# Tail of the mixture-of-experts phase: loading of the last down-projection piece, and TensorE's waits and warm-up in the last item's down projection

A Trainium2 kernel in raw Bass, reviewed for correctness before it was run.

## The reference

~~~python
import math
import jax, jax.numpy as jnp
from jax import lax
import numpy as np
D_MODEL = 1024
BATCH = 1
SEQ = 256
DEPTH = 1
N_META = 16
S5_GROUP = 16
S5_GROUPS = 32
S5_WIDTH = S5_GROUP * S5_GROUPS
S5_STATE = 64
DT_MIN = 0.001
DT_MAX = 0.1
HG_HEADS = 4
HG_HEAD_DIM = 128
HG_WIDTH = HG_HEADS * HG_HEAD_DIM
CHUNK = 64
N_BRANCH = 2
IN_WIDTH = S5_WIDTH + 4 * HG_WIDTH + N_BRANCH * D_MODEL
IN_SPLITS = (S5_WIDTH, S5_WIDTH + HG_WIDTH, S5_WIDTH + 2 * HG_WIDTH,
             S5_WIDTH + 3 * HG_WIDTH, S5_WIDTH + 4 * HG_WIDTH)
N_EXPERTS = 32
TOP_K = 4
D_EXPERT = D_MODEL
SWIGLU_ALPHA = 1.702
SWIGLU_LIMIT = 7.0
MOE_BLOCK = 256
EPS = 1e-6
kernel_name = "hybrid_s5_hgrn2_moe_meta"
def rmsnorm(x, gain):
    x32 = x.astype(jnp.float32)
    y = x32 * lax.rsqrt(jnp.mean(x32 * x32, axis=-1, keepdims=True) + EPS)
    return (y * gain.astype(jnp.float32)).astype(x.dtype)
def s5_mixer(u, lam_re, lam_im, log_dt, b_re, b_im, c_re, c_im, d_skip, w_glu):
    f32 = jnp.float32
    bsz, seq_len, _ = u.shape
    u32 = u.astype(f32).reshape(bsz, seq_len, S5_GROUPS, S5_GROUP)
    lam = lax.complex(lam_re.astype(f32), lam_im.astype(f32))
    dt = jnp.exp(log_dt.astype(f32))[:, None]
    lam_bar = jnp.exp(lam * dt)
    b_mat = lax.complex(b_re.astype(f32), b_im.astype(f32))
    b_bar = ((lam_bar - 1.0) / lam)[:, :, None] * b_mat
    bu = jnp.einsum('gph,blgh->blgp', b_bar, u32.astype(jnp.complex64))
    a = jnp.broadcast_to(lam_bar, bu.shape)
    def combine(left, right):
        a_l, b_l = left
        a_r, b_r = right
        return a_r * a_l, a_r * b_l + b_r
    _, states = lax.associative_scan(combine, (a, bu), axis=1)
    c_mat = lax.complex(c_re.astype(f32), c_im.astype(f32))
    y = jnp.real(jnp.einsum('ghp,blgp->blgh', c_mat, states)) + d_skip.astype(f32) * u32
    y = jax.nn.gelu(y.reshape(bsz, seq_len, S5_WIDTH))
    return y * jax.nn.sigmoid(y @ w_glu.astype(f32))
def hgrn2_mixer(q, fpre, v, g, lb, gn_gain):
    f32 = jnp.float32
    bsz, seq_len, _ = q.shape
    f = lb + (1.0 - lb) * jax.nn.sigmoid(fpre.astype(f32))
    logf = jnp.log(f)
    k = 1.0 - f
    q = jax.nn.silu(q.astype(f32))
    v = v.astype(f32)
    pad = CHUNK - N_META
    def to_chunks(t):
        t = jnp.pad(t, ((0, 0), (pad, 0), (0, 0)))
        n_chunks = t.shape[1] // CHUNK
        t = t.reshape(bsz, n_chunks, CHUNK, HG_HEADS, HG_HEAD_DIM)
        return t.transpose(1, 0, 3, 2, 4)
    qc, kc, vc, lc = to_chunks(q), to_chunks(k), to_chunks(v), to_chunks(logf)
    bc = jnp.cumsum(lc, axis=3)
    causal = jnp.tril(jnp.ones((CHUNK, CHUNK), dtype=bool))[:, :, None]
    def step(state, inp):
        qi, ki, vi, bi = inp
        diff = bi[:, :, :, None, :] - bi[:, :, None, :, :]
        decay = jnp.exp(jnp.where(causal, diff, -jnp.inf))
        scores = jnp.einsum('bhid,bhjd,bhijd->bhij', qi, ki, decay)
        o = scores @ vi + jnp.einsum('bhid,bhde->bhie', qi * jnp.exp(bi), state)
        b_last = bi[:, :, -1:, :]
        state = (jnp.exp(b_last[:, :, 0, :, None]) * state
                 + jnp.einsum('bhjd,bhje->bhde', ki * jnp.exp(b_last - bi), vi))
        return state, o
    s0 = jnp.zeros((bsz, HG_HEADS, HG_HEAD_DIM, HG_HEAD_DIM), f32)
    _, o = lax.scan(step, s0, (qc, kc, vc, bc))
    o = o.transpose(1, 0, 3, 2, 4).reshape(bsz, -1, HG_HEADS, HG_HEAD_DIM)[:, pad:]
    o = o * lax.rsqrt(jnp.mean(o * o, axis=-1, keepdims=True) + EPS)
    o = o.reshape(bsz, seq_len, HG_WIDTH) * gn_gain.astype(f32)
    return o * jax.nn.silu(g.astype(f32))
def moe(xn, w_router, b_router, w_gate_up, b_gate_up, w_down, b_down):
    f32 = jnp.float32
    bsz, seq_len, d = xn.shape
    tokens = xn.reshape(-1, d)
    n_tok = tokens.shape[0]
    logits = (tokens @ w_router + b_router).astype(f32)
    top_logits, top_idx = lax.top_k(logits, TOP_K)
    top_w = jax.nn.softmax(top_logits, axis=-1)
    n_assign = n_tok * TOP_K
    flat_e = top_idx.reshape(-1).astype(jnp.int32)
    flat_tok = jnp.repeat(jnp.arange(n_tok, dtype=jnp.int32), TOP_K)
    flat_w = top_w.reshape(-1)
    order = jnp.argsort(flat_e)
    sorted_e = flat_e[order]
    counts = jnp.bincount(flat_e, length=N_EXPERTS).astype(jnp.int32)
    padded = (counts + MOE_BLOCK - 1) // MOE_BLOCK * MOE_BLOCK
    padded_end = jnp.cumsum(padded)
    padded_start = padded_end - padded
    start = jnp.cumsum(counts) - counts
    rank = jnp.arange(n_assign, dtype=jnp.int32) - start[sorted_e]
    dest = padded_start[sorted_e] + rank
    n_blocks = -(-n_assign // MOE_BLOCK) + N_EXPERTS
    n_rows = n_blocks * MOE_BLOCK
    row_tok = jnp.full((n_rows,), n_tok, dtype=jnp.int32).at[dest].set(flat_tok[order])
    row_w = jnp.zeros((n_rows,), f32).at[dest].set(flat_w[order])
    block_start = jnp.arange(n_blocks, dtype=jnp.int32) * MOE_BLOCK
    block_e = jnp.minimum(jnp.searchsorted(padded_end, block_start, side='right'), N_EXPERTS - 1)
    tokens_pad = jnp.concatenate([tokens, jnp.zeros((1, d), tokens.dtype)], axis=0)
    x_rows = tokens_pad[row_tok].reshape(n_blocks, MOE_BLOCK, d)
    def expert_block(args):
        xb, e = args
        gu = xb @ w_gate_up[e] + b_gate_up[e]
        gate = jnp.minimum(gu[:, ::2], SWIGLU_LIMIT)
        up = jnp.clip(gu[:, 1::2], -SWIGLU_LIMIT, SWIGLU_LIMIT)
        glu = gate * jax.nn.sigmoid(gate * SWIGLU_ALPHA)
        return ((up + 1.0) * glu) @ w_down[e] + b_down[e]
    y_rows = lax.map(expert_block, (x_rows, block_e)).reshape(n_rows, d)
    y = jax.ops.segment_sum(y_rows * row_w[:, None].astype(y_rows.dtype), row_tok,
                            num_segments=n_tok + 1)[:n_tok]
    return y.reshape(bsz, seq_len, d).astype(xn.dtype)
def setup_inputs(seed: int = 0) -> dict:
    key = jax.random.key(seed)
    ks = jax.random.split(key, 32)
    f32 = jnp.float32
    nrm = lambda k, shape, scale: jax.random.normal(k, shape, f32) * scale
    L_ = DEPTH
    x = jax.random.normal(ks[0], (BATCH, SEQ, D_MODEL), f32)
    meta_tokens = nrm(ks[1], (N_META, D_MODEL), 1.0)
    norm1_gain = 1.0 + nrm(ks[2], (L_, D_MODEL), 0.02)
    w_in = nrm(ks[3], (L_, D_MODEL, IN_WIDTH), D_MODEL ** -0.5)
    s5_lambda_re = -0.5 * jnp.exp(nrm(ks[4], (L_, S5_GROUPS, S5_STATE), 0.01))
    s5_lambda_im = (jnp.pi * jnp.arange(S5_STATE, dtype=f32))[None, None, :] + nrm(ks[5], (L_, S5_GROUPS, S5_STATE), 0.01)
    s5_log_dt = jax.random.uniform(ks[6], (L_, S5_GROUPS), f32, math.log(DT_MIN), math.log(DT_MAX))
    s5_b_re = nrm(ks[7], (L_, S5_GROUPS, S5_STATE, S5_GROUP), (2 * S5_GROUP) ** -0.5)
    s5_b_im = nrm(ks[8], (L_, S5_GROUPS, S5_STATE, S5_GROUP), (2 * S5_GROUP) ** -0.5)
    s5_c_re = nrm(ks[9], (L_, S5_GROUPS, S5_GROUP, S5_STATE), (2 * S5_STATE) ** -0.5)
    s5_c_im = nrm(ks[10], (L_, S5_GROUPS, S5_GROUP, S5_STATE), (2 * S5_STATE) ** -0.5)
    s5_d = nrm(ks[11], (L_, S5_GROUPS, S5_GROUP), 1.0)
    s5_w_glu = nrm(ks[12], (L_, S5_WIDTH, S5_WIDTH), S5_WIDTH ** -0.5)
    hgrn_lb_logits = nrm(ks[13], (L_ + 1, HG_WIDTH), 0.1)
    hgrn_norm_gain = 1.0 + nrm(ks[14], (L_, HG_WIDTH), 0.02)
    w_branch_s5 = nrm(ks[15], (L_, S5_WIDTH, D_MODEL), S5_WIDTH ** -0.5)
    w_branch_hgrn = nrm(ks[16], (L_, HG_WIDTH, D_MODEL), HG_WIDTH ** -0.5)
    w_out = nrm(ks[17], (L_, D_MODEL, D_MODEL), D_MODEL ** -0.5)
    norm2_gain = 1.0 + nrm(ks[18], (L_, D_MODEL), 0.02)
    w_router = nrm(ks[19], (L_, D_MODEL, N_EXPERTS), D_MODEL ** -0.5)
    b_router = nrm(ks[20], (L_, N_EXPERTS), 0.01)
    w_gate_up = nrm(ks[21], (L_, N_EXPERTS, D_MODEL, 2 * D_EXPERT), D_MODEL ** -0.5)
    b_gate_up = nrm(ks[22], (L_, N_EXPERTS, 2 * D_EXPERT), 0.01)
    w_down = nrm(ks[23], (L_, N_EXPERTS, D_EXPERT, D_MODEL), D_EXPERT ** -0.5)
    b_down = nrm(ks[24], (L_, N_EXPERTS, D_MODEL), 0.01)
    final_norm_gain = 1.0 + nrm(ks[25], (D_MODEL,), 0.02)
    return {"x": x, "meta_tokens": meta_tokens, "norm1_gain": norm1_gain, "w_in": w_in,
            "s5_lambda_re": s5_lambda_re, "s5_lambda_im": s5_lambda_im, "s5_log_dt": s5_log_dt,
            "s5_b_re": s5_b_re, "s5_b_im": s5_b_im, "s5_c_re": s5_c_re, "s5_c_im": s5_c_im,
            "s5_d": s5_d, "s5_w_glu": s5_w_glu, "hgrn_lb_logits": hgrn_lb_logits,
            "hgrn_norm_gain": hgrn_norm_gain, "w_branch_s5": w_branch_s5, "w_branch_hgrn": w_branch_hgrn,
            "w_out": w_out, "norm2_gain": norm2_gain, "w_router": w_router, "b_router": b_router,
            "w_gate_up": w_gate_up, "b_gate_up": b_gate_up, "w_down": w_down, "b_down": b_down,
            "final_norm_gain": final_norm_gain}
def reference(x, meta_tokens, norm1_gain, w_in, s5_lambda_re, s5_lambda_im, s5_log_dt,
              s5_b_re, s5_b_im, s5_c_re, s5_c_im, s5_d, s5_w_glu, hgrn_lb_logits,
              hgrn_norm_gain, w_branch_s5, w_branch_hgrn, w_out, norm2_gain, w_router, b_router,
              w_gate_up, b_gate_up, w_down, b_down, final_norm_gain):
    f32 = jnp.float32
    bsz = x.shape[0]
    meta = jnp.broadcast_to(meta_tokens[None].astype(x.dtype), (bsz, N_META, D_MODEL))
    h = jnp.concatenate([meta, x], axis=1)
    lower_bounds = jnp.cumsum(jax.nn.softmax(hgrn_lb_logits.astype(f32), axis=0), axis=0)
    for l in range(DEPTH):
        xn = rmsnorm(h, norm1_gain[l])
        proj = xn @ w_in[l]
        u, q, fpre, v, og, gates = jnp.split(proj, IN_SPLITS, axis=-1)
        y_s5 = s5_mixer(u, s5_lambda_re[l], s5_lambda_im[l], s5_log_dt[l], s5_b_re[l], s5_b_im[l],
                        s5_c_re[l], s5_c_im[l], s5_d[l], s5_w_glu[l])
        y_hg = hgrn2_mixer(q, fpre, v, og, lower_bounds[l], hgrn_norm_gain[l])
        gate_s5, gate_hg = jnp.split(jax.nn.sigmoid(gates.astype(f32)), N_BRANCH, axis=-1)
        merged = (gate_s5 * (y_s5 @ w_branch_s5[l].astype(f32))
                  + gate_hg * (y_hg @ w_branch_hgrn[l].astype(f32)))
        h = h + merged.astype(h.dtype) @ w_out[l]
        h = h + moe(rmsnorm(h, norm2_gain[l]), w_router[l], b_router[l], w_gate_up[l],
                    b_gate_up[l], w_down[l], b_down[l])
    y = rmsnorm(h, final_norm_gain)[:, N_META:]
    return y
_drawn_inputs = setup_inputs
def setup_inputs(seed=0):
    import zlib
    import numpy as np
    out = dict(_drawn_inputs(seed))
    spreads = {}
    factors = {'s5_lambda_re': 200.0,
     'hgrn_lb_logits': 3.065,
     'hgrn_norm_gain': 2.841,
     'b_gate_up': 8.0,
     'b_down': 8.0,
     'final_norm_gain': 21.922,
     's5_lambda_im': 27.776,
     's5_log_dt': 31.496,
     's5_b_re': 34.928,
     's5_b_im': 52.752,
     's5_c_re': 27.056,
     's5_c_im': 25.032}
    for name, (base, spread) in spreads.items():
        noise = np.random.default_rng([zlib.crc32(name.encode()), seed]).standard_normal(out[name].shape)
        drawn = base * np.exp(spread * noise) if base else spread * noise
        out[name] = __import__('jax').numpy.asarray(drawn.astype(out[name].dtype))
    for name, factor in factors.items():
        out[name] = (out[name] * factor).astype(out[name].dtype)
    return out
~~~

## The kernel before

This version passed the check below.

Parts that the change does not touch are left out, as marked.

~~~python
from contextlib import ExitStack
import numpy as np
import concourse.bass as bass
from concourse import mybir
F32 = mybir.dt.float32
I32 = mybir.dt.int32
U32 = mybir.dt.uint32
BF16 = mybir.dt.bfloat16
ALU = mybir.AluOpType
ACT = mybir.ActivationFunctionType
AX = mybir.AxisListType.X
P = 128
META, SEQ = 16, 256
TOK = META + SEQ
D = 1024
KD = D // P
W5 = 512
KW = W5 // P
HEADS = 4
STATES = 32 * 64
ST = STATES // P
TT = SEQ // P
E = 32
TOPK = 4
SLOTS = 64
EXTRA = 20
ITEMS = E + EXTRA
UP, DOWN = 4, 2
PIECES = UP + DOWN
PC = 4096
PLACES = 10
HEAD, ROUND = 2, 5
HOME = [4, 5, 2, 3, 8, 9, 6, 7, 0, 1]
RING = 8
EPS = 1e-6
LIMIT = 7.0
LEVELS = [64, 32, 16, 8, 4, 2, 1]
MAGIC = 1.5 * 2.0 ** 23
TWO_PI = 6.2831850
GELU_C = 2 * 0.7978845608028654
C_ID, C_TRI, C_MASK = 0, P, 2 * P
C_T = C_MASK + len(LEVELS) * 64
C_IE = C_T + TOK
C_IS = C_IE + E
C_GC = C_IS + SLOTS
C_GB = C_GC + 4
C_PI = C_GB + 2
C_SEL = C_PI + 1
C_ALL = C_SEL + META
# ... lines 50 to 69 left out
def build(nc, a, out):
    with ExitStack() as ctx:
        def sb(name, shape, dt=F32):
            return ctx.enter_context(nc.sbuf_tensor(name, shape, dt))
        def sem(name):
            return ctx.enter_context(nc.semaphore(name))
        ringf = sb("ring", [P, RING * PC])
        cst = sb("cst", [P, C_ALL])
        x = sb("x", [P, TT, D])
# ... lines 79 to 88 left out
        def at(t, lo, *dims):
            n = int(np.prod(dims))
            v = t[:, lo:lo + n]
            if len(dims) == 1:
                return v
            names = "abcd"[:len(dims)]
            return v.rearrange("p (%s) -> p %s" % (" ".join(names), " ".join(names)),
                               **{k: d for k, d in zip(names, dims)})
        gatesf, w_mix = mixed[:, 0:2 * KD * SEQ], mixed[:, 2 * KD * SEQ:14336]
        gates = gatesf.rearrange("p (a b) -> p a b", a=2 * KD)
        BEYOND = 6144
        def home(place, n=1):
            if HOME[place] < RING:
                return ringf[:, HOME[place] * PC:(HOME[place] + n) * PC]
            lo = BEYOND + (HOME[place] - RING) * PC
            return mixed[:, lo:lo + n * PC]
        prow = early[0:24, 0:P]
        grow1 = early[0:8, P:2 * P]
        grow = early[0:2, 2 * P:6 * P]
        SPLIT = 3 * E
# ... lines 109 to 114 left out
        iota_s = cst[:, C_IS:C_IS + SLOTS]
        L0 = 6 * PC
        xnT = at(ringf, L0, KD, TOK)
        uT = at(ringf, L0 + 2176, KW, TOK)
        v_m = ringf[0:META, L0 + 3264:L0 + 3264 + W5]
        L1 = 7 * PC
        v_a = at(ringf, L1, TT, W5)
        ogT = at(ringf, L1 + 1024, KW, SEQ)
        blk = at(ringf, L1 + 2048, 4, 4, P)
        win = [at(ringf, s * 4096, KD, 512) for s in range(2)]
        qT = at(ringf, 2 * PC, KW, SEQ)
        kT = at(ringf, 2 * PC + 1024, KW, TOK)
        bT = at(ringf, 2 * PC + 2112, KW, TOK)
        xmn = ringf[0:META, 2 * PC:2 * PC + D]
        xm = ringf[0:META, 2 * PC + 1024:2 * PC + 1024 + D]
        s5r = at(ringf[0:ST], 2 * PC + 2112, 8, P)
        s5w = at(ringf, 2 * PC + 3136, 9, ST)
        B0 = 3 * PC
        NT = TOK
        work = [at(ringf, B0 + i * NT, NT) for i in range(17)]
# ... lines 135 to 166 left out
        kc = at(ringf, M0 + 10768, 1024)
        dec = [at(ringf, M0 + 4672, 1024), at(ringf, 2 * PC + 3072, 1024)]
        tmpl = at(rout, 512, 8, 64)
        khTm = rout[0:META, 0:W5]
# ... lines 171 to 194 left out
        ohb = cst[0:SPLIT, C_MASK + 640:C_MASK + 640 + SLOTS // 2].bitcast(BF16)
        fgain = ringf[:, HOME[2] * PC:HOME[2] * PC + D]
        gain1, gain2, gain_x = pcol[:, 0:8], pcol[:, 8:16], pcol[:, 32:40]
        banks = [ctx.enter_context(nc.psum_tensor(f"ps{2 * i}", [P, 1024], F32)) for i in range(4)]
        ps = [banks[i // 2][:, 512 * (i % 2):512 * (i % 2) + 512] for i in range(8)]
        lg, ex, mask = ([rout[:, 64 * j + 32 * t:64 * j + 32 * t + E] for t in range(TT)] for j in range(3))
        mx = [rout[:, 320 + 8 * t:328 + 8 * t] for t in range(TT)]
        nmx = [rout[:, 336 + t:337 + t] for t in range(TT)]
        den = [rout[:, 338 + t:339 + t] for t in range(TT)]
        ixf = [rout[:, 340 + 4 * t:344 + 4 * t] for t in range(TT)]
        cnt, cx, first = (rout[0:E, 348 + j:349 + j] for j in range(3))
        neg = rout[0:E, 352:352 + P]
        oh = rout[0:E, 480:480 + ITEMS + 2]
        oh_up = [rout[E * g:E * (g + 1), 480:480 + ITEMS + 2] for g in range(1, 4)]
        oh_all = rout[:, 480:480 + ITEMS + 2]
        ohc = rout[0:E, 534:534 + EXTRA]
        j3 = rout[0:E, 576:576 + 3 * EXTRA]
        half = rout[0:1, 636:638]
        slT = rout[0:E, 640:640 + SEQ]
        wtT = rout[0:E, 896:896 + SEQ]
        islot = at(rout, 1152, TT, ITEMS + 2)
        iwt = at(rout, 1264, TT, ITEMS + 2)
        slot, wt = ([table[:, t, 0:E] for t in range(TT)] for table in (islot, iwt))
        s = {}
        for n in """consts xload0 xload1 meta rows ident_in gain1_in gain1_turned gain1_ready s5rows bload cload glu_w branch5_w branchh_w out_w expert_rows
                    router_w router_b lastgain win0 win0_rest win1 out_stored
                    ones_set u_moved xs_ready turned_x xnT_ready turned_m
                    rows_turned s5rows_turned s5cols_ready s5r_exp s5r_ang s5r_sin s5r_v
                    bz_ready b_turned b_laid c_turned c_laid
                    proj proj_free bu bu_free ph rounded sines xs5 ysum
                    gelu_in gelu_sig g5_ready glu_mm glu_sig q_sig og_sig logf
                    kq_ready kc_ready og_gated c_ready decay_in decay_out level_in level_mm level_used diag_mm
                    eb_out kh_in kh_exp kh_ready kh_turned khT_ready st_mm st1_ready stot_ready
                    qe_ready o_mm o2_ready ms_mm yh_ready y5_ready gate_sig br_mm mrg_ready wo_mm
                    x2_ready logit_mm logits_in exped mask_ready
                    rank_mm slot_ready tr_mm cnt_ready start_mm oh_ready item_mm idx_ready
                    rms_out pcol_in inv_m xm_ready ohb_used mixed sum_turned sumT_ready wrt_ready inv_ready count_ready og_used first_picks
                    pick_ready gathered xg_ready gate_in gate_sg h_done
                    ct_mm ct_ready ysl_ready comb0 comb1 piece_used w_last xgs_ready xg_turned
                    grow_in down_bias
                    acol dch ach w_gate w_up ohb_ready h_turned hT_ready w_pickw var_in root_out bias_rounded bias_left bias_ready""".split():
            s[n] = sem(n)
        landed = [sem(f"landed{i}") for i in range(PLACES)]
        x_d = a["x"].rearrange("b (t p) d -> p (b t) d", p=P)
        win_d = a["w_in"].rearrange("l (k p) n -> p (l k) n", p=P)
        gu_d = a["w_gate_up"].rearrange("l e (i p u j) n -> p (l e i) u (j n)", i=UP // 2, p=P, u=2)
        gu2_d = a["w_gate_up"].rearrange("l e (i p j) n -> p (l e i) (j n)", i=UP // 2, p=P)
        dn_d = a["w_down"].rearrange("l e (p i q) n -> p (l e) i (q n)", i=DOWN, p=P)
        dn2_d = a["w_down"].rearrange("l e (p q) n -> p (l e) (q n)", p=P)
        GROUPS = [0, 2, 1, 3, 4, 5, 6, 7, 8]
        NG = len(GROUPS)
        V_GROUP = 3
        SUM_PARTS = (NG, 0)
        PROJ = [(n, m) for n in range(NG) for m in range(3 if GROUPS[n] == V_GROUP else 4)]
        PROJ.insert(PROJ.index((V_GROUP + 1, 1)), SUM_PARTS)
        LOOP_TILES = [(3, 1), (2, 1), (2, 1), (1, 2), (2, 1), (2, 1), (2, 1), (2, 0)]
        def load_piece(q, e, r, i=None):
            i, place = r % PIECES if i is None else i, r % PLACES
            if i < UP:
                q.dma_start(home(place).rearrange("p (a n) -> p a n", a=1), gu_d[:, bass.ds(e * (UP // 2) + i // 2, 1), i % 2, :])\
                    .then_inc(landed[place], 16)
            else:
                q.dma_start(home(place).rearrange("p (a n) -> p a n", a=1), dn_d[:, bass.ds(e, 1), i - UP, :])\
                    .then_inc(landed[place], 16)
        def load_pair(q, e, r):
            i, place = r % PIECES, r % PLACES
            src = gu2_d[:, bass.ds(e * (UP // 2) + i // 2, 1), :] if i < UP else dn2_d[:, bass.ds(e, 1), :]
            q.dma_start(home(place, 2).rearrange("p (a n) -> p a n", a=1), src).then_inc(landed[place], 16)
        ALONE = PLACES + ROUND * PIECES
        LAST_ALONE = ALONE - UP - PIECES
        BEFORE_LAST = HEAD + ROUND - 2
        LAST_SLOTS = [(j, i) for j in range(2) for i in range(UP)] + [(j, UP + i) for j in range(2) for i in range(DOWN)]
        def slot_of(m, i, last):
            if last and m >= BEFORE_LAST:
                return BEFORE_LAST * PIECES + LAST_SLOTS.index((m - BEFORE_LAST, i))
            return m * PIECES + i
        def in_pair(r):
            return r % (ROUND * PIECES) // 2 != PLACES // 2
        def landing(r, q, last):
            turns = 16 * (r // PLACES + 1)
            if q is None:
                return turns
            if r % 2 == 0:
                return q * (16 * ROUND * PIECES // PLACES) + turns
            if in_pair(r) and not (last and r >= LAST_ALONE):
                return None
            once_more = 16 * (ALONE // PLACES) + 16
            if r % PLACES != 1:
                return once_more
            return q * 16 + once_more + (16 if last and r > LAST_ALONE + PLACES else 0)
        block = ctx.enter_context(nc.Block())
        @block.sync
        def _(sp):
            for t in range(TT):
                sp.dma_start(x[:, t, :], x_d[:, t, :]).then_inc(s["xload%d" % t], 16)
            for n in range(NG):
# ... lines 291 to 306 left out
                    for g in range(3):
                        sp.dma_start(bias_in[E * g:E * (g + 1), :], a["b_gate_up"].rearrange("l e n -> (l e) n")).then_inc(s["expert_rows"], 16)
                if n == 4:
                    sp.dma_start(w_b5, a["w_branch_s5"].rearrange("l (k p) n -> p (l k) n", p=P)).then_inc(s["branch5_w"], 16)
                if n == 5:
                    sp.dma_start(w_bh, a["w_branch_hgrn"].rearrange("l (k p) n -> p (l k) n", p=P)).then_inc(s["branchh_w"], 16)
            sp.wait_ge(s["proj"], len(PROJ))
            sp.dma_start(w_out, a["w_out"].rearrange("l (k p) n -> p (l k) n", p=P)).then_inc(s["out_w"], 16)
            sp.wait_ge(s["o_mm"], 1)
            for r in (0, 1, 2):
                load_piece(sp, 0, r)
            sp.wait_ge(s["og_used"], 1)
            load_piece(sp, 1, 7)
            sp.wait_ge(s["yh_ready"], 2)
            sp.wait_ge(s["br_mm"], 8)
            for r in (3, 4):
                load_piece(sp, 0, r)
            sp.wait_ge(s["br_mm"], 16)
            sp.dma_start(wrt, a["w_router"].rearrange("l (k p) n -> p (l k) n", p=P)).then_inc(s["router_w"], 16)
            sp.dma_start(brt, a["b_router"].to_broadcast([P, E])).then_inc(s["router_b"], 16)
            load_piece(sp, 0, 5)
            sp.wait_ge(s["ysl_ready"], 1)
            for h in range(2):
                sp.dma_start(ysl[SLOTS * h:SLOTS * h + E, :],
                             a["b_down"].rearrange("l e n -> (l e) n")[:, 512 * h:512 * h + 512]).then_inc(s["down_bias"], 16)
            sp.wait_ge(s["wo_mm"], 5)
            for r in (6, 8, 9):
                load_piece(sp, 1, r)
            for r in range(PLACES, PLACES + ROUND * PIECES):
                sp.wait_ge(s["piece_used"], r - PLACES + 1)
                load_piece(sp, r // PIECES, r)
            sp.wait_ge(s["idx_ready"], 1)
            rounds = sp.value_load(idx[0:1, ITEMS + 2:ITEMS + 3], min_val=(E - HEAD) // ROUND, max_val=(ITEMS - HEAD) // ROUND)
            def load_last_two(q):
                for n, (j, i) in enumerate(LAST_SLOTS):
                    r = BEFORE_LAST * PIECES + n
                    if i in (0, UP):
                        e = sp.value_load(idx[0:1, bass.ds(q * ROUND + BEFORE_LAST + j, 1)], min_val=0, max_val=E - 1)
                    sp.wait_ge(s["piece_used"], q * (ROUND * PIECES) + (r - PLACES + 1))
                    load_piece(sp, e, r, i)
            def load_more(q, lo, hi, last=False):
                e = None
                for r in range(lo, hi):
                    if e is None or r % PIECES == 0:
                        e = sp.value_load(idx[0:1, bass.ds(q * ROUND + r // PIECES, 1)], min_val=0, max_val=E - 1)
                    if not in_pair(r) or (last and r >= LAST_ALONE):
                        sp.wait_ge(s["piece_used"], q * (ROUND * PIECES) + (r - PLACES + 1))
                        load_piece(sp, e, r)
                    elif r % 2 == 0:
                        sp.wait_ge(s["piece_used"], q * (ROUND * PIECES) + (r - PLACES + 2))
                        load_pair(sp, e, r)
            last_round = sp.value_load(idx[0:1, ITEMS + 3:ITEMS + 4], min_val=(E - HEAD) // ROUND - 1, max_val=(ITEMS - HEAD) // ROUND - 1)
            with sp.Fori(1, last_round) as q:
                load_more(q, PLACES, ALONE)
            load_more(last_round, PLACES, BEFORE_LAST * PIECES, True)
            load_last_two(last_round)
            sp.wait_ge(s["piece_used"], rounds * (ROUND * PIECES) + (HEAD * PIECES - PLACES + 1))
            sp.dma_start(fgain, a["final_norm_gain"].rearrange("(o n) -> o n", o=1).to_broadcast([P, D])).then_inc(s["lastgain"], 16)
            for t in range(TT):
                for b in range(2):
                    hs = slice(512 * b, 512 * b + 512)
                    sp.wait_ge(s["w_last"], 2 * t + b + 1)
                    sp.dma_start(out.rearrange("b (t p) d -> p (b t) d", p=P)[:, t, hs], x2[:, t, hs]).then_inc(s["out_stored"], 16)
            sp.wait_ge(s["out_stored"], 16 * 2 * TT)
        @block.gpsimd
        def _(pool):
            nc.gpsimd.memset(ones[:, :], 1.0).then_inc(s["ones_set"], 1)
            pr = lambda n, k: a[n].rearrange("l (k p) -> (l k) p", p=P)
            pool.dma_start(xm[:, :], a["meta_tokens"]).then_inc(s["meta"], 16)
            pool.dma_start(prow[0:8, :], pr("norm2_gain", 8)).then_inc(s["rows"], 16)
            pool.dma_start(prow[8:16, :], pr("hgrn_lb_logits", 8)).then_inc(s["rows"], 16)
            pool.dma_start(prow[16:20, :], pr("hgrn_norm_gain", 4)).then_inc(s["rows"], 16)
            pool.dma_start(grow, a["norm2_gain"].rearrange("l (i c) -> (l i) c", c=4 * P)).then_inc(s["grow_in"], 16)
            pool.dma_start(prow[20:24, :], a["s5_d"].rearrange("l (k g) h -> (l k) (g h)", k=4)).then_inc(s["rows"], 16)
            for m in range(KW):
                pool.wait_ge(s["proj_free"], m + 1)
                if m:
                    pool.wait_ge(s["u_moved"], 32 * m)
                for h in range(2):
# ... lines 386 to 388 left out
            pool.wait_ge(s["gain1_turned"], 1)
            nc.gpsimd.tensor_copy(bias_parts, bias_in).then_inc(s["bias_rounded"], 1)
            pool.wait_ge(s["bias_rounded"], 1)
            nc.gpsimd.tensor_tensor(out=bias_in, in0=bias_in, in1=bias_parts, op=ALU.subtract).then_inc(s["bias_left"], 1)
            pool.wait_ge(s["bias_left"], 1)
            nc.gpsimd.tensor_copy(bias_parts[E:2 * E, :], bias_in[E:2 * E, :])
            nc.gpsimd.tensor_copy(bias_parts[2 * E:3 * E, :], bias_in[2 * E:3 * E, :]).then_inc(s["bias_rounded"], 1)
            pool.wait_ge(s["bias_rounded"], 2)
            nc.gpsimd.tensor_tensor(out=bias_in[2 * E:3 * E, :], in0=bias_in[2 * E:3 * E, :], in1=bias_parts[2 * E:3 * E, :], op=ALU.subtract)\
                .then_inc(s["bias_left"], 1)
            pool.wait_ge(s["bias_left"], 2)
            nc.gpsimd.tensor_copy(bias_parts[2 * E:3 * E, :], bias_in[2 * E:3 * E, :]).then_inc(s["bias_ready"], 1)
        @block.scalar
        def _(act):
            n_ach = [0]
            def link(ins):
                n_ach[0] += 1
                ins.then_inc(s["ach"], 1)
                act.wait_ge(s["ach"], n_ach[0])
            def f(o, i, fn, **k):
                return nc.scalar.activation(o, i, fn, **k)
# ... lines 410 to 414 left out
            def root(n, v):
                act.wait_ge(s["var_in"], n)
                f(v, v, ACT.Sqrt).then_inc(s["root_out"], 1)
            def mean_root(v, n):
                return f(v, v, ACT.Sqrt, scale=1.0 / D, bias=zero_c[0:n, 2:3])
            nc.scalar.preload_act_table(ACT.Sqrt)
            act.wait_ge(s["var_in"], 1)
            mean_root(small[:, 4:5], P).then_inc(s["root_out"], 1)
            act.wait_ge(s["xload1"], 16)
            link(f(xsq[1], x[:, 1, :], ACT.Square, accum_out=small[:, 5:6]))
            mean_root(small[:, 5:6], P).then_inc(s["root_out"], 1)
            act.wait_ge(s["meta"], 16)
            link(f(xmn, xm[:, :], ACT.Square, accum_out=small[0:META, 8:9]))
            mean_root(small[0:META, 8:9], META).then_inc(s["root_out"], 1)
            act.wait_ge(s["s5rows"], 48)
            f(s5r[:, 2, :].rearrange("p (g n) -> p g n", g=2), small[0:ST, 0:2].unsqueeze(2).to_broadcast([ST, 2, 64]), ACT.Exp)\
# ... lines 431 to 466 left out
            def next_proj(n=1):
                for _ in range(n):
                    if len(dsts) == KD:
                        act.wait_ge(s["bias_ready"], 1)
                    d = dsts.pop(0)
                    proj_copy(*d) if isinstance(d, tuple) else proj_copy(d)
# ... lines 473 to 486 left out
            for i in range(ST):
# ... lines 488 to 498 left out
                if i == 0:
# ... lines 500 to 502 left out
                    last.then_inc(s["c_laid"], 1)
                if i % 2 == 1 and i < ST - 1:
                    next_proj(before - 1)
                if i == ST - 2:
                    act.wait_ge(s["acol"], 1)
                    link(f(small[:, 20:24], small[:, 16:20], ACT.Sigmoid, scale=-1.0))
                    f(small[:, 24:28], small[:, 20:24], ACT.Identity, scale=-1.0, bias=ones[:, 0:1])
# ... lines 510 to 544 left out
            while dsts:
                next_proj()
            act.wait_ge(s["proj_free"], len(PROJ))
            for b in range(4):
                f(gates[:, 4 * b:4 * b + 4, :], gates[:, 4 * b:4 * b + 4, :], ACT.Sigmoid).then_inc(s["gate_sig"], 1)
# ... lines 550 to 605 left out
            nc.scalar.preload_act_table(ACT.Sqrt)
            act.wait_ge(s["piece_used"], last_item * PIECES + UP)
            f(ysl, ps[2][:, :], ACT.Copy).then_inc(s["ysl_ready"], 1)
            combine_parts(n_items)
            act.wait_ge(s["piece_used"], n_items * PIECES)
            f(ysl, ps[2][:, :], ACT.Copy).then_inc(s["ysl_ready"], 1)
            for t in range(TT):
                act.wait_ge(s[("comb0", "comb1")[t]], n_items + 1)
                link(f(squares, banks[3 - t][:, :], ACT.Square, accum_out=small[:, 40 + t:41 + t]))
                f(small[:, 40 + t:41 + t], small[:, 40 + t:41 + t], ACT.Sqrt, scale=1.0 / D, bias=zero_c[:, 2:3])\
                    .then_inc(s["root_out"], 1)
        @block.tensor
        def _(pe):
            def mm(o, l, r, start, stop):
                return nc.tensor.matmul(o, l, r, start=start, stop=stop, skip_group_check=True)
            def tr(o, i, n=P):
                return nc.tensor.transpose(o, i, ident[0:n, 0:n])
            def keep_warm(n, bank=2):
                for _ in range(n):
                    mm(ps[bank][:, 0:P], ones[:, :], ones[:, :], True, True)
# ... lines 626 to 780 left out
            for h in range(HEADS):
                hs = slice(h * P, (h + 1) * P)
                last = mm(ps[7][:, hs], khT[:, h, :], v_a[:, 0, hs], h == 0, h == 3)
            last.then_inc(s["st_mm"], 1)
# ... lines 785 to 796 left out
            def branch(br, m):
                w, y = ((w_b5, y5), (w_bh, yh))[br]
                b, j = m // 2, m % 2
                for k in range(KW):
                    last = mm(ps[4 * br + b][:, j * SEQ:(j + 1) * SEQ], w[:, k, m * P:(m + 1) * P], y[:, k, :],
                              k == 0 and j == 0, k == KW - 1)
                last.then_inc(s["br_mm"], 1)
            pe.wait_ge(s["branch5_w"], 16)
            pe.wait_ge(s["y5_ready"], 1)
            pe.wait_ge(s["proj_free"], len(PROJ))
            pe.wait_ge(s["level_used"], 7)
            branch(0, 0)
# ... lines 809 to 818 left out
            def times_w_out(t, lo, hi, bank):
                for k in range(KD):
                    if t == 0 and lo == 0 and k % 2 == 0:
                        pe.wait_ge(s["mrg_ready"], k // 2 + 1)
                    last = mm(ps[bank][:, 0:hi - lo], mrg[:, k, t * P:(t + 1) * P], w_out[:, k, lo:hi], k == 0, k == KD - 1)
# ... lines 824 to 865 left out
            gather_part(0)
            pe.wait_ge(s["bias_ready"], 1)
            pe.wait_ge(s["ohb_ready"], 1)
            add_bias(0)
            add_bias(1).then_inc(s["ohb_used"], 1)
            keep_warm(2)
            pe.wait_ge(s["mask_ready"], 2)
            mm(ps[5][:, 64:64 + E], tri, mask[1], True, False)
# ... lines 874 to 915 left out
            def turn_last(w1, bank=0):
                pe.wait_ge(s["w_pickw"], w1)
                for t in range(TT):
                    last = tr(ps[bank][:, t * P:(t + 1) * P], pickw[:, t, :, :].rearrange("p a b -> p (a b)"))
                last.then_inc(s["ct_mm"], 1)
            def add_last(w, first=False):
                pe.wait_ge(s["ct_ready"], w + 1)
                pe.wait_ge(s["ysl_ready"], w + 1)
                for t, sm in ((0, "comb0"), (1, "comb1")):
                    for b in range(2):
                        hs = slice(SLOTS * b, SLOTS * (b + 1))
                        last = mm(ps[(6, 4)[t] + b][:, :], ctr[hs, t * P:(t + 1) * P], ysl[hs, :], first, True)
                    last.then_inc(s[sm], 1)
            turn_gathered(0, 7)
            def add_tokens(t, b):
                mm(ps[(6, 4)[t] + b][:, :], ident, x[:, t, 512 * b:512 * b + 512], False, True)
            def landed_piece(m, i, q, last):
                r = slot_of(m, i, last)
                count = landing(r, q, last)
                if count is not None:
                    pe.wait_ge(landed[r % PLACES], count)
                return home(r % PLACES)
            def gate_up(m, w, q=None, last=False):
                pe.wait_ge(s["xg_ready"], w + 1)
                if m > 0:
                    pe.wait_ge(s["ohb_ready"], w + 1)
                    pe.wait_ge(s["ct_ready"], w + 1)
                    add_bias(0)
                    add_bias(1).then_inc(s["ohb_used"], 1)
                for i in range(UP):
                    piece = landed_piece(m, i, q, last).rearrange("p (j b c h x) -> p j b h c x", j=2, b=2, h=2, x=8)
                    for j in range(2):
                        for b in range(2):
                            for h in range(2):
                                end = mm(ps[b][SLOTS * h:SLOTS * (h + 1), :], xgT[:, i % 2, j, i // 2, :], piece[:, j, b, h, :, :],
                                         False, i == UP - 1 and j == 1)
                    end.then_inc(s["piece_used"], 1)
                    if q is None and i == 1 and m >= HEAD + ROUND - 4:
                        add_tokens((m - 3) // 2, (m - 3) % 2)
                    if m == 1 and i == 0:
                        first_of_further()
                    if m == 1 and i == 2:
                        slots_in_rows()
                    if q is None and m == 2 and i == 0:
                        further_items()
            def turn_h(w):
                pe.wait_ge(s["h_done"], w + 1)
                for c in range(4):
                    end = tr(ps[3][:, c * P:(c + 1) * P], up.rearrange("p (c q) -> p q c", q=4)[:, c, :])
                end.then_inc(s["h_turned"], 1)
            def down(m, w, q=None, last=False):
                pe.wait_ge(s["hT_ready"], w + 1)
                for i in range(DOWN):
                    piece = landed_piece(m, UP + i, q, last)
                    for c in range(4):
                        for h in range(2):
                            end = mm(ps[2][SLOTS * h:SLOTS * (h + 1), :], hT[:, c, i, :],
                                     piece[:, c * D + 512 * h:c * D + 512 * h + 512], i == 0 and c == 0, i == DOWN - 1 and c == 3)
                    end.then_inc(s["piece_used"], 1)
            def item(m, q=None, last=False):
                w = m if q is None else pe.snap(q * ROUND + m)
                on = (lambda v: v) if q is None else pe.snap
                gate_up(m, w, q, last)
                gather(on(w + 1), 2)
                if m == 0:
                    turn_last(1, 3)
                    pe.wait_ge(s["down_bias"], 32)
                add_last(w, m == 0)
                turn_h(w)
                turn_gathered(on(w + 1), 1)
                turn_last(on(w + 2))
                down(m, w, q, last)
            def last_two(q):
                w0 = pe.snap(q * ROUND + BEFORE_LAST)
                w1 = pe.snap(q * ROUND + BEFORE_LAST + 1)
                gate_up(BEFORE_LAST, w0, q, True)
                gather(w1, 2)
                add_last(w0)
                turn_h(w0)
                turn_gathered(w1, 1)
                turn_last(pe.snap(w0 + 2))
                gate_up(BEFORE_LAST + 1, w1, q, True)
                down(BEFORE_LAST, w0, q, True)
                turn_h(w1)
                add_last(w1)
                turn_last(pe.snap(w1 + 2))
                down(BEFORE_LAST + 1, w1, q, True)
            for m in range(HEAD + ROUND):
                item(m)
            pe.wait_ge(s["count_ready"], 1)
            n_rounds = pe.value_load(idx[0:1, ITEMS + 2:ITEMS + 3], min_val=(E - HEAD) // ROUND, max_val=(ITEMS - HEAD) // ROUND)
            last_round = pe.value_load(idx[0:1, ITEMS + 3:ITEMS + 4], min_val=(E - HEAD) // ROUND - 1, max_val=(ITEMS - HEAD) // ROUND - 1)
            with pe.Fori(1, last_round) as q:
                for m in range(HEAD, HEAD + ROUND):
                    item(m, q)
            for m in range(HEAD, BEFORE_LAST):
                item(m, last_round, True)
            last_two(last_round)
            add_last(n_rounds * ROUND + HEAD)
        @block.vector
        def _(dve):
            n_dch = [0]
            V = nc.vector
            def link(ins):
                n_dch[0] += 1
                ins.then_inc(s["dch"], 1)
                dve.wait_ge(s["dch"], n_dch[0])
            def tt(o, i0, i1, op):
                return V.tensor_tensor(out=o, in0=i0, in1=i1, op=op)
# ... lines 1025 to 1030 left out
            MU, AD, SU = ALU.mult, ALU.add, ALU.subtract
# ... lines 1032 to 1035 left out
            def scaled(n, v, inv, dst, src):
                dve.wait_ge(s["root_out"], n)
                link(V.reciprocal(inv, v))
                return ts(dst, src, inv, None, MU)
# ... lines 1040 to 1043 left out
            dve.wait_ge(s["xload0"], 16)
            V.tensor_tensor_reduce(xsq[0], x[:, 0, :], x[:, 0, :], 1.0, 0.0, MU, AD, small[:, 4:5]).then_inc(s["var_in"], 1)
            scaled(1, small[:, 4:5], small[:, 6:7], xs[0], x[:, 0, :]).then_inc(s["xs_ready"], 1)
            dve.wait_ge(s["gain1_turned"], 1)
# ... lines 1048 to 1057 left out
            C = lambda j: s5w[:, j, :]
# ... lines 1059 to 1095 left out
            def mark(ins):
                n_dch[0] += 1
                ins.then_inc(s["dch"], 1)
                return n_dch[0]
            def after(n):
                dve.wait_ge(s["dch"], n)
            def fraction(i):
                dve.wait_ge(s["ph"], i + 1)
# ... lines 1104 to 1123 left out
            dve.wait_ge(s["pcol_in"], 1)
            tt(small[:, 16:20], pcol[:, 20:24], pcol[:, 16:20], SU).then_inc(s["acol"], 1)
            dve.wait_ge(s["b_turned"], 1)
            for c in range(2):
                last = V.tensor_copy(blk[:, c, :, :], ps[2 + c][:, :].rearrange("p (a n) -> p a n", a=4))
            last.then_inc(s["b_laid"], 1)
            fraction(1)
            z = slice(META, TOK)
            for i in range(ST):
                re, im = ps[2 + 2 * (i % 2)][:, 0:TOK], ps[3 + 2 * (i % 2)][:, 0:TOK]
# ... lines 1134 to 1157 left out
                if i == 0:
                    dve.wait_ge(s["c_turned"], 1)
                if i >= 8 and i % 4 == 0:
                    dve.wait_ge(s["ysum"], i // 4 - 1)
                after(n02)
# ... lines 1163 to 1304 left out
            def expert_of(w):
                return V.tensor_copy(ohb, oh_all[0:SPLIT, bass.ds(w, 1)].to_broadcast([SPLIT, SLOTS]))
            expert_of(0).then_inc(s["ohb_ready"], 1)
            def add_mixers(n, t, lo, hi, bank):
                dve.wait_ge(s["wo_mm"], n)
                tt(x[:, t, lo:hi], ps[bank][:, 0:hi - lo], x[:, t, lo:hi], AD).then_inc(s["mixed"], 1)
            def second_norm(t):
                link(V.tensor_tensor_reduce(x2[:, t, :], x[:, t, :], x[:, t, :], 1.0, 0.0, MU, AD, small[:, 32 + t:33 + t]))
                ts(small[:, 32 + t:33 + t], small[:, 32 + t:33 + t], 1.0 / D, EPS, MU, AD).then_inc(s["var_in"], 1)
            def inverse(t):
                dve.wait_ge(s["root_out"], 4 + t)
                V.reciprocal(small[:, 34 + t:35 + t], small[:, 32 + t:33 + t]).then_inc(s["inv_ready"], 1)
            def chosen(t):
# ... lines 1318 to 1385 left out
            for t in range(TT):
                last = V.tensor_copy(pickw[:, t, :, 0:E], wt[t].unsqueeze(1).to_broadcast([P, 2, E]))
            last.then_inc(s["w_pickw"], 1)
            def weights_of(w):
                dve.wait_ge(s["ct_mm"], w + 1)
                for t in range(TT):
                    for h in range(2):
                        last = ts(pickw[:, t, h, :], iota_s, islot[:, t, bass.ds(w, 1)], iwt[:, t, bass.ds(w, 1)],
                                  ALU.is_equal, MU)
                last.then_inc(s["w_pickw"], 1)
            def one_item(w, more=True):
                if more:
                    picks(w + 1).then_inc(s["pick_ready"], 1)
                dve.wait_ge(s["piece_used"], w * PIECES + (UP if more else UP - DOWN))
                pair = [ps[b][:, :].rearrange("p (f g) -> p g f", g=2) for b in range(2)]
                for b in range(2):
                    last = ts(gt[:, 256 * b:256 * (b + 1)], pair[b][:, 0, :], LIMIT, None, ALU.min)
                last.then_inc(s["gate_in"], 1)
                for b in range(2):
                    last = ts(up[:, 256 * b:256 * (b + 1)], pair[b][:, 1, :], LIMIT, -LIMIT, ALU.min, ALU.max)
                last.then_inc(s["w_gate"], 1)
                dve.wait_ge(s["w_gate"], w + 1)
                stt(up, up, 1.0, gt, AD, MU).then_inc(s["w_up"], 1)
                dve.wait_ge(s["w_up"], w + 1)
                dve.wait_ge(s["gate_sg"], w + 1)
                tt(up, up, sgm, MU).then_inc(s["h_done"], 1)
                weights_of(w)
                dve.wait_ge(s["h_turned"], w + 1)
                V.tensor_copy(hT, ps[3][:, :].rearrange("p (a b c) -> p a b c", a=4, b=2)).then_inc(s["hT_ready"], 1)
                if more:
                    take_gathered(w + 1, 1)
                if more:
                    dve.wait_ge(s["ohb_used"], w + 1)
                    expert_of(w + 1).then_inc(s["ohb_ready"], 1)
            one_item(0)
            dve.wait_ge(s["start_mm"], 1)
# ... lines 1422 to 1428 left out
            ts(idx[0:1, ITEMS + 4:ITEMS + 5], half[:, 0:1], float(ROUND), float(E - 2), MU, AD)
            ts(idx[0:1, ITEMS:ITEMS + 1], half[:, 0:1], float(ROUND), float(E), MU, AD).then_inc(s["count_ready"], 1)
            js, ja, jb = (j3[:, EXTRA * k:EXTRA * (k + 1)] for k in range(3))
            link(ts(js, iota_e[0:E, 0:EXTRA], first, None, SU))
# ... lines 1433 to 1456 left out
            for t in range(TT):
                dve.wait_ge(s["root_out"], 6 + t)
                link(V.reciprocal(small[:, 42 + t:43 + t], small[:, 40 + t:41 + t]))
                for b in range(2):
                    hs = slice(512 * b, 512 * b + 512)
                    stt(x2[:, t, hs], ps[(6, 4)[t] + b], small[:, 42 + t:43 + t], fgain[:, hs], MU, MU).then_inc(s["w_last"], 1)
_INS = ["x", "meta_tokens", "norm1_gain", "w_in", "s5_lambda_re", "s5_lambda_im", "s5_log_dt", "s5_b_re",
# ... lines 1464 to 1466 left out
def kernel(**inputs):
# ... lines 1468 to 1473 left out
    for n, v in arrays.items():
        feeds[f"in_{n}"] = v
        views[n] = nc.dram_tensor(f"in_{n}", v.shape, mybir.dt.from_np(v.dtype), kind="ExternalInput").ap()
    out = nc.dram_tensor("out_0", (1, SEQ, D), F32, kind="ExternalOutput").ap()
# ... lines 1478 to 1481 left out
~~~

## The change

The end of the kernel waits on the last weight piece from HBM, so the change shortens that exposed wait. The final down piece is loaded as two DMAs of half the columns each. The first reports on the place's usual `landed` semaphore and the second on a new `last_half`, so TensorE can start on the first two column blocks while the rest is still arriving. In the last item, three small throwaway matmuls into bank 0 run before each down piece, to keep the PE clock warm while TensorE waits for the weights.

~~~diff
--- before.py
+++ after.py
@@ -231,9 +231,9 @@
                     rms_out pcol_in inv_m xm_ready ohb_used mixed sum_turned sumT_ready wrt_ready inv_ready count_ready og_used first_picks
                     pick_ready gathered xg_ready gate_in gate_sg h_done
                     ct_mm ct_ready ysl_ready comb0 comb1 piece_used w_last xgs_ready xg_turned
                     grow_in down_bias
-                    acol dch ach w_gate w_up ohb_ready h_turned hT_ready w_pickw var_in root_out bias_rounded bias_left bias_ready""".split():
+                    acol dch ach w_gate w_up ohb_ready h_turned hT_ready w_pickw var_in root_out last_half bias_rounded bias_left bias_ready""".split():
             s[n] = sem(n)
         landed = [sem(f"landed{i}") for i in range(PLACES)]
         x_d = a["x"].rearrange("b (t p) d -> p (b t) d", p=P)
         win_d = a["w_in"].rearrange("l (k p) n -> p (l k) n", p=P)
@@ -342,9 +342,15 @@
                     r = BEFORE_LAST * PIECES + n
                     if i in (0, UP):
                         e = sp.value_load(idx[0:1, bass.ds(q * ROUND + BEFORE_LAST + j, 1)], min_val=0, max_val=E - 1)
                     sp.wait_ge(s["piece_used"], q * (ROUND * PIECES) + (r - PLACES + 1))
-                    load_piece(sp, e, r, i)
+                    if n + 1 < len(LAST_SLOTS):
+                        load_piece(sp, e, r, i)
+                        continue
+                    for half, landing_of in ((0, landed[r % PLACES]), (1, s["last_half"])):
+                        cols = slice(PC // 2 * half, PC // 2 * (half + 1))
+                        sp.dma_start(home(r % PLACES)[:, cols].rearrange("p (a n) -> p a n", a=1), dn_d[:, bass.ds(e, 1), i - UP, cols])\
+                            .then_inc(landing_of, 16)
             def load_more(q, lo, hi, last=False):
                 e = None
                 for r in range(lo, hi):
                     if e is None or r % PIECES == 0:
@@ -965,10 +971,14 @@
                 end.then_inc(s["h_turned"], 1)
             def down(m, w, q=None, last=False):
                 pe.wait_ge(s["hT_ready"], w + 1)
                 for i in range(DOWN):
+                    if last and m > BEFORE_LAST:
+                        keep_warm(3, 0)
                     piece = landed_piece(m, UP + i, q, last)
                     for c in range(4):
+                        if last and m > BEFORE_LAST and i == DOWN - 1 and c == 2:
+                            pe.wait_ge(s["last_half"], 16)
                         for h in range(2):
                             end = mm(ps[2][SLOTS * h:SLOTS * (h + 1), :], hT[:, c, i, :],
                                      piece[:, c * D + 512 * h:c * D + 512 * h + 512], i == 0 and c == 0, i == DOWN - 1 and c == 3)
                     end.then_inc(s["piece_used"], 1)
~~~

## The check

The check is the build for the chip, then a run in the instruction-level simulator with its race detector on. The run must end, and the outputs must be finite and agree with the reference within bounds. The ways it can end:

A. it passes
B. a data race: two accesses to the same memory (SBUF, PSUM or DRAM) that nothing orders, a PSUM bank conflict among them
C. a semaphore race: a wait that different increments can meet, or an increment or clear that is not ordered with a wait and can change what the wait sees
D. deadlock or hang: instructions wait on each other for ever, whether the build finds the cycle, the simulator stops, or the run times out
E. NaN or inf turns up in an output or on the way
F. wrong values: finite, but they differ from the reference by more than the check allows
G. a read of memory that was never written or still holds another tile's data, or an access out of bounds
H. the build refuses the kernel: no space, an operand or instruction that the hardware rules do not allow, or a check of the builder such as low-precision accumulation
I. the chip stops the program with an error

## The review, before the run

**Split DMA.** The last slot is n = 11, so r = 5·6 + 11 = 41, place 1, `HOME[1]` = 5, inside `ringf`. `cols` is 0:2048 and then 2048:4096. Source and destination are both [128, 1, 2048], and i − UP = 1 is in range. The reuse wait on `piece_used` still stands before both DMAs. Safe. The name `half` is local to `load_last_two` and does not disturb the `rout` view.

**Counts.** `landed[1]` still rises by 16 for r = 41, so `landing(41, q, True)` is unchanged. `last_half` receives one DMA of 16 and is waited on once, outside any loop. Each half has its own semaphore, so neither can fill the other's count. About 156 semaphores exist.

**Piece reads.** c = 0, 1 read columns 0:2048, covered by `landed`. c = 2, 3 read 2048:4096, after `pe.wait_ge(s["last_half"], 16)`. The order is right, and SP waits on nothing that comes later, so there is no cycle.

**Guard.** `last and m > BEFORE_LAST` holds only for m = 6 in `last_two`. The dynamic loop and the other items are untouched.

**Bank 0, the least trusted place.** `keep_warm(3, 0)` issues `mm(ps[bank][:, 0:P], ones, ones, True, True)`, which overwrites `ps[0][:, 0:128]` with 128.0. TensorE's order in `last_two` is `turn_h(w1)`, `add_last(w1)`, `turn_last(pe.snap(w1 + 2))`, `down(BEFORE_LAST + 1, ...)`.

`turn_last` defaults to bank 0. It transposes the last item's combine weights into `ps[0][:, 0:256]`, and t = 0 occupies exactly columns 0:128. Those values must be copied to `ctr` before the closing `add_last(n_rounds * ROUND + HEAD)`, which waits for `ct_ready` at n_items + 1. The copy appears to be ACT's `combine_parts(n_items)`, whose body is not shown.

In every other item with `m > 0`, `gate_up` protects this bank: it runs `pe.wait_ge(s["ct_ready"], w + 1)` before `add_bias` writes bank 0 again. The new warm-up has no such wait. The only wait between `turn_last(w1 + 2)` and the first warm-up is `pe.wait_ge(s["hT_ready"], w + 1)`.

That wait cannot stand in for `ct_ready`. DVE raises `hT_ready` after `weights_of(w1)` and `h_turned`. `weights_of(w1)` needs `ct_mm` only at w1 + 1, which the previous item's transpose supplies. So `hT_ready` does not depend on the last transpose, still less on the copy that follows it.

DVE can finish `hT` while TensorE is in `add_last(w1)`, so TensorE may go straight from the transposes to the ones matmuls. The reader has only then been released by `ct_mm`. The warm-up before i = 1 is no better: the only new waits before it are on a weight landing, which does not depend on the copy either.

The result is a PE write and an engine read of the same PSUM bytes with nothing ordering them. The PSUM page of the Trainium skill says a TensorE write and a ScalarE or VectorE access to one bank and quadrant at once is a collision, and the hardware does not arbitrate. If the write lands first, `ctr` for the first 128 tokens holds 128.0 in place of routing weights and the output is wrong. The race detector should report the unordered access before the comparison.

**Other readers of bank 0.** DVE's reads of gate and up for w1 finish before `h_done`, hence before `turn_h(w1)`. Clearing bank 0's written-bits does no harm, since nothing accumulates there later. `ps[2]`, which the down matmuls use, is not touched by the warm-up. `ones` is initialised.

**Numerics.** Order and values of the down accumulation are unchanged.

A repair is to warm a bank with no pending reader, or to wait for `ct_ready` at w1 + 2 first.

A 5%, B 83%, C 1%, D 1%, E 1%, F 7%, G 1%, H 1%, I 0%

Forecast: B.

## The result

The version failed with a data race.

~~~text
PsumBankConflict: PSUM bank conflict (core 0): Activation READ(ps0) and the earlier PE WRITE(ps0) both use PSUM bank 0, partitions 0-31, and nothing orders them: the earlier instruction is PE instruction #2923 and engine Activation is only synchronized with PE instructions through #2920. Two engines may not access one 2048-byte PSUM bank within the same 32-partition quadrant at the same time, reads included and whether or not their bytes overlap (here partitions 0-127 on PE and 0-127 on Activation): the bank is one single-ported RAM per partition and the hardware does not arbitrate. On trn2 the NEFF runs to completion and NRT reports TRAINIUM_NC_ERROR_TYPE_PSUM_COLLISION (NRT_EXEC_COMPLETED_WITH_ERR, code 1004), a colliding read can return corrupted data and a colliding Activation or DVE write is mostly dropped; measured for every pairing of a PE write, an Activation read or write and a DVE read or write in one block, clean across quadrants and across banks. Order the two with a semaphore wait, or put them on different banks. (neuron-cc's scheduler fences such pairs, in a pass concourse does not run; Tile serializes the accesses to each PSUM bank.)
Prior Instruction I-3625 :  PE Matmult out=[dt.float32@ps0_set:[[1024, 128], [1, 128]]] in=[dt.float32@ones_set:[[128, 128], [1, 128]], dt.float32@ones_set:[[128, 128], [1, 128]]] start_tensor_calc=True stop_tensor_calc=True tile_size=(128, 128) tile_position=(0, 0) 
Current Instruction I-1255 : ACT Activation wait:S[ct_mm]>=R[Activation_tmp_1252] out=[dt.float32@cst_set+256:[[1095, 128], [1, 256]]] in=[dt.float32@ps0_set:[[1024, 128], [1, 256]], 0, 1, 0] func=ActivationFunctionType.Copy  update:S[ct_ready]++1
~~~

## The repair

A later version passed the same check. Against the failing version:

~~~diff
--- before.py
+++ after.py
@@ -967,19 +967,19 @@
             def turn_h(w):
                 pe.wait_ge(s["h_done"], w + 1)
                 for c in range(4):
                     end = tr(ps[3][:, c * P:(c + 1) * P], up.rearrange("p (c q) -> p q c", q=4)[:, c, :])
                 end.then_inc(s["h_turned"], 1)
             def down(m, w, q=None, last=False):
                 pe.wait_ge(s["hT_ready"], w + 1)
                 for i in range(DOWN):
                     if last and m > BEFORE_LAST:
-                        keep_warm(3, 0)
+                        keep_warm(3, 1)
                     piece = landed_piece(m, UP + i, q, last)
                     for c in range(4):
                         if last and m > BEFORE_LAST and i == DOWN - 1 and c == 2:
                             pe.wait_ge(s["last_half"], 16)
                         for h in range(2):
                             end = mm(ps[2][SLOTS * h:SLOTS * (h + 1), :], hT[:, c, i, :],
                                      piece[:, c * D + 512 * h:c * D + 512 * h + 512], i == 0 and c == 0, i == DOWN - 1 and c == 3)
                     end.then_inc(s["piece_used"], 1)
             def item(m, q=None, last=False):
~~~

## Why

The fault is the bank chosen in `keep_warm(3, 0)`. That call issues `mm(ps[bank][:, 0:P], ones[:, :], ones[:, :], True, True)` into bank 0. In the last item, bank 0 holds the transposed combine weights, which ScalarE may not have copied out yet.

The relevant part of `last_two` on TensorE, in code order, is this:

- `turn_h(w1)` turns the hidden activations into `ps[3]`.
- `add_last(w1)` runs.
- `turn_last(pe.snap(w1 + 2))` transposes `pickw` into `ps[0][:, 0:256]`, since `bank=0` is the default, and raises `ct_mm`.
- `down(BEFORE_LAST + 1, w1, q, True)` waits for `hT_ready` at w1 + 1 and then starts the warm-up.

ScalarE's copy is released by `ct_mm`, reads those 256 columns and raises `ct_ready`. The tool prints exactly that instruction: `wait:S[ct_mm]>=R[Activation_tmp_1252]`, an input of `[1, 256]` from ps0, an output at `cst_set+256`, and `update:S[ct_ready]++1`. The prior instruction is a PE matmul of `ones_set` by `ones_set` into 128 columns of ps0.

The `ct_mm` wait orders the copy after the transposes. Nothing orders it against the warm-up matmuls that follow. The message says so: the PE write is #2923, and Activation is synchronized with PE only through #2920.

The wait in front of the warm-up cannot close the gap. DVE raises `hT_ready` after `weights_of(w1)` and after `h_turned`. `weights_of(w1)` waits for `ct_mm` at w1 + 1. Each item w leaves `ct_mm` at w + 2, because item 0 calls `turn_last` once more, so the previous item already supplies w1 + 1. The last transpose brings `ct_mm` to w1 + 2, and the copy behind it brings `ct_ready` to w1 + 2. Nothing that DVE does before `hT_ready` depends on either.

The unchanged code kept this bank safe. After each `turn_last(w + 2)`, the next writer of bank 0 was the following item's `gate_up`. It runs `pe.wait_ge(s["ct_ready"], w + 1)` with its own w before `add_bias(0)`. The last item has no following `gate_up`, so the change added a bank 0 writer where that wait no longer comes.

The repair is one argument: `keep_warm(3, 1)`. `ps[1]` is a different 2 KiB bank. Its last reads in the code printed are DVE's gate and up operations of w1. They precede `h_done`, which `turn_h(w1)` waits for before `down`. No later reader of `ps[1]` appears in the lines printed. This removes the overlap and also the overwrite of the weights, so it is a cure and not only a silenced check.

The two half-piece DMAs, `last_half`, the wait at `c == 2` and the warm-up itself all stay as they were in the version that passed. The two DMAs, `last_half` and the wait at `c == 2` have no part in the failure. Waiting for `ct_ready` at w + 2 before a bank 0 warm-up would also order the pair, at the price of holding TensorE (not run).

#2923 is only three PE instructions after #2920, and the second group of warm-ups comes after eight down matmuls, so the write is one of the three before the first down piece. The body of `combine_parts` is left out, so placing the copy there is an inference from its position in ScalarE's tail.

## On a chip

Yes, it can do harm. The Trainium skill's PSUM page says that a TensorE write meeting a ScalarE read in one bank and quadrant raises `PSUM_COLLISION` (status 1004), and that the read mostly returns wrong data. By the code, if the warm-up runs wholly before the copy, no collision occurs, but 128.0 replaces the combine weights of the first 128 tokens; whether the two meet on a real run is timing that nothing shown settles.

## The review in hindsight

The review was right in cause, bank and letter. The deciding step was to ask what bank 0 still held when `down` began, and to find that `turn_last` "defaults to bank 0" with its copy still pending.

It then tested the one wait that might have covered the copy: "`hT_ready` does not depend on the last transpose, still less on the copy that follows it." It did so with a count: `weights_of(w1)` needs `ct_mm` only at w1 + 1, which the previous item's transpose supplies. It also compared the new writer with `gate_up`, which waits for `ct_ready` before writing the same bank, and saw that the new writer lacks that wait.

The reader's engine was given only as likely, since the body of `combine_parts` is left out. The tool confirmed that it is Activation. The first half of the suggested repair, "warm a bank with no pending reader", is what the later version did.

## What to carry to other kernels

A throwaway matmul is still a PSUM write. Before choosing its bank, find every value in that bank that is still to be read or added to, whatever its columns, and the semaphore each reader raises when done, and check that TensorE has waited for that count, or for a later one that shows the reads done, as `h_done` does here for `ps[1]`. When a loop's last trip gets extra work, see which wait protected the buffer in the other trips, because it may sit at the head of the next trip, which the last one does not have. A wait that releases the reader orders it only after the earlier writes; it does not hold back the writer's next instruction.
